# A change to a kernel

A Trainium2 kernel in raw Bass. Each change is traced through the code before it is run; then its result is given, and at the end why.

## The inputs

From the reference program:

~~~python
D_MODEL = 1024
BATCH = 1
SEQ = 1024
DEPTH = 1
DEC_BATCH = 8
DEC_SEQ = 4
PAST_LEN = 256
PAGE_SIZE = 128
SSM_WIDTH = D_MODEL // 2
SSM_GROUP_CH = 16
N_SSM_GROUPS = SSM_WIDTH // SSM_GROUP_CH
SSM_STATE = 64
HEAD_DIM = 64
HEADS_PER_GROUP = D_MODEL // 256
WINDOWS = (128, 512, 2048)
DILATIONS = (1, 4, 16)
N_ATTN_GROUPS = len(WINDOWS)
ATTN_QKV_WIDTH = N_ATTN_GROUPS * HEADS_PER_GROUP * HEAD_DIM
ATTN_OUT_WIDTH = HEADS_PER_GROUP * HEAD_DIM
IN_PROJ_WIDTH = SSM_WIDTH + 3 * ATTN_QKV_WIDTH
N_EXPERT_GROUPS = 4
EXPERTS_PER_GROUP = 8
N_EXPERTS = N_EXPERT_GROUPS * EXPERTS_PER_GROUP
TOP_K_IN_GROUP = 2
EXPERT_FF = D_MODEL // 4
RMS_EPS = 1e-6
NEG_INF = -1e30
kernel_name = "hybrid_s5_dilated_attn_hmoe_step"
~~~

The reference program's inputs, by name, type and shape:

~~~text
x_prompt: float32 [1, 1024, 1024]
x_sample: float32 [8, 4, 1024]
cache_k_w128: float32 [1, 8, 128, 4, 64]
cache_v_w128: float32 [1, 8, 128, 4, 64]
cache_k_w512: float32 [1, 8, 256, 4, 64]
cache_v_w512: float32 [1, 8, 256, 4, 64]
cache_k_w2048: float32 [1, 8, 256, 4, 64]
cache_v_w2048: float32 [1, 8, 256, 4, 64]
state_ssm_re: float32 [1, 8, 32, 64]
state_ssm_im: float32 [1, 8, 32, 64]
c_prompt: float32 [1, 1024]
c_sample: float32 [8, 1024]
w_ada: float32 [1, 1024, 6144]
b_ada: float32 [1, 6144]
g_norm_mix: float32 [1, 1024]
g_norm_ffn: float32 [1, 1024]
g_final: float32 [1024]
w_in: float32 [1, 1024, 2816]
ssm_a_re: float32 [1, 32, 64]
ssm_a_im: float32 [1, 32, 64]
ssm_b_re: float32 [1, 32, 64, 16]
ssm_b_im: float32 [1, 32, 64, 16]
ssm_c_re: float32 [1, 32, 16, 64]
ssm_c_im: float32 [1, 32, 16, 64]
ssm_log_step: float32 [1, 32]
ssm_d: float32 [1, 512]
w_glu: float32 [1, 512, 512]
w_br_ssm: float32 [1, 512, 1024]
w_br_attn: float32 [1, 256, 1024]
w_mgate: float32 [1, 1024, 2048]
b_mgate: float32 [1, 2048]
w_out: float32 [1, 1024, 1024]
w_router_grp: float32 [1, 1024, 4]
b_router_grp: float32 [1, 4]
w_router_exp: float32 [1, 1024, 32]
b_router_exp: float32 [1, 32]
w_exp_gate: float32 [1, 32, 1024, 256]
w_exp_up: float32 [1, 32, 1024, 256]
w_exp_down: float32 [1, 32, 256, 1024]
~~~

## The kernel

This version passes the check below. Parts that the changes do not touch are left out, as marked.

~~~python
import math
from contextlib import ExitStack
import numpy as np
import concourse.bass as bass
from concourse import mybir
ALU = mybir.AluOpType
ACT = mybir.ActivationFunctionType
AX = mybir.AxisListType
F32 = mybir.dt.float32
I32 = mybir.dt.int32
U32 = mybir.dt.uint32
P = 128
D = 1024
KT = D // P
SEQ = 1024
DEC_B, DEC_T = 8, 4
NS = DEC_B * DEC_T
N = SEQ + NS
TT = SEQ // P
NT = TT + 1
# ... lines 21 to 23 left out
GROUPS = 3
# ... lines 25 to 31 left out
NE, NG, EPG, FF = 32, 4, 8, 256
# ... lines 33 to 46 left out
WB = 256
# ... lines 48 to 51 left out
        self.sem, self.n = sem, 0
    def step(self, eng, ins):
        self.n += 1
        ins.then_inc(self.sem, 1)
        eng.wait_ge(self.sem, self.n)
def build(nc, I, O, scratch):
    ctx = ExitStack()
    with ctx:
        def sb(name, shape, dt=F32, stack=ctx):
            return stack.enter_context(nc.sbuf_tensor(name, shape, dt))
        front_sems = []
        def sem(name):
            if front_sems is not None:
                s = nc.alloc_semaphore(name)
                front_sems.append(s)
                return s
            return ctx.enter_context(nc.semaphore(name))
        ident = sb("ident", [P, P])
        band_mask = sb("band_mask", [P, 2 * P])
        pair_mask = sb("pair_mask", [P, P])
# ... lines 72 to 77 left out
        v_mem = sb("v_new", [P, 3 * WB])
# ... lines 79 to 82 left out
        big = sb("big", [P, 19584])
# ... lines 84 to 87 left out
        psum = ctx.enter_context(nc.psum_tensor("psum", [P, 8, 512], F32))
# ... lines 89 to 161 left out
        with ExitStack() as st:
# ... lines 163 to 212 left out
            with nc.Block() as block:
                @block.sync
                def _(sp):
# ... lines 216 to 218 left out
                    sp.dma_start(xr[0:NS, TT, :], I["x_sample"].rearrange("b t d -> (b t) d")).then_inc(s_xrow[1], 16)
                    for n, blk in enumerate(order):
                        if n >= RING:
# ... lines 222 to 224 left out
                            elif old in QK:
                                sp.wait_ge(s_pr, nth[QK.index(old), "P3"])
# ... lines 227 to 274 left out
                def _(pe):
# ... lines 276 to 281 left out
                    nc.tensor.transpose(bank[0][:, 256:336], p_rows[:, :], ident[0:80, 0:80]).then_inc(s_ct, 1)
# ... lines 283 to 425 left out
                    for n in range(order.index(("v", 0)), len(order)):
# ... lines 427 to 432 left out
                        if kind == "v":
                            for t in range(NT):
# ... lines 435 to 437 left out
                                if e in v_unit:
                                    pe.wait_ge(s_vt, v_unit.index(e) + 1)
# ... lines 440 to 470 left out
                def _(act):
# ... lines 472 to 481 left out
                    for part, tiles in enumerate((range(4), range(4, NT))):
# ... lines 483 to 487 left out
                        act.sem_inc(s_ssq, 1)
# ... lines 489 to 532 left out
                def _(dve):
# ... lines 534 to 543 left out
                    def copy_ada(b):
# ... lines 545 to 559 left out
                        if b % 4 == 3:
                            dve.sem_inc(s_vready, 1)
# ... lines 562 to 641 left out
                    dve.sem_inc(s_modv, 1)
# ... lines 643 to 655 left out
                    def modulate_samples():
# ... lines 657 to 659 left out
                        V.tensor_tensor(h_s, h_s, mod_t[:, 0:8, 1:9].unsqueeze(3).to_broadcast(per_seq), ALU.add).then_inc(s_hmd, 1)
# ... lines 661 to 752 left out
        with ExitStack() as st:
# ... lines 754 to 760 left out
            with nc.Block() as block:
# ... lines 762 to 788 left out
                def _(pe):
# ... lines 790 to 817 left out
                    def u_step(i):
# ... lines 819 to 832 left out
                        pe.wait_ge(s_uc, TT + half)
# ... lines 834 to 881 left out
                def _(dve):
                    V = nc.vector
                    for i in range(NU + 1):
                        if i < NU:
# ... lines 886 to 898 left out
                            V.tensor_reduce(o_sb[:, i % OB, :, HD].rearrange("p (k r) -> p r k", r=2),
                                            s_sb[:, i % 2, :, 0:w], AX.X, ALU.max, negate=True).then_inc(s_nm, 1)
                        if i < U_STEPS:
                            t, half = i // 2, i % 2
                            if t == TT:
                                dve.wait_ge(s_uu, TT + half + 1)
# ... lines 905 to 965 left out
                def _(sp):
# ... lines 967 to 972 left out
                    for u, (g, t) in enumerate(att):
# ... lines 974 to 977 left out
                        if u == 2 * TT:
                            sp.wait_ge(s_uu, TT)
# ... lines 980 to 1025 left out
        s_kc, s_vc = [sem(f"cache_k{g}_loaded") for g in range(GROUPS)], [sem(f"cache_v{g}_loaded") for g in range(GROUPS)]
# ... lines 1027 to 1051 left out
        with ExitStack() as st:
# ... lines 1053 to 1079 left out
            with nc.Block() as block:
# ... lines 1081 to 1143 left out
                def _(pe):
# ... lines 1145 to 1159 left out
                    T_.transpose(bank[3][:, 0:48], par_rows[:, :], ident[0:48, 0:48]).then_inc(s_pt4, 1)
# ... lines 1161 to 1170 left out
                    for g in range(GROUPS):
# ... lines 1172 to 1200 left out
                        nc.tensor.transpose(bank[1][0:NS, 256:256 + P], p2[:, DK[g]:DK[g] + NS], ident[:, :]).then_inc(s_ptp, 1)
                        fill(f"values{g}")
                        pe.wait_ge(s_pte, g + 1)
                        pe.wait_ge(s_vc[g], 16 * (KB[g] if g < 2 else 16))
# ... lines 1205 to 1228 left out
                def _(dve):
# ... lines 1230 to 1241 left out
                    V.tensor_copy(par_rows[32:48, :].rearrange("p (r s) -> p r s", r=2),
                                  ls[32:48, :].unsqueeze(2).to_broadcast([16, 2, SSM_S])).then_inc(s_dtr, 1)
# ... lines 1244 to 1250 left out
                    dve.sem_inc(s_a3, 1)
# ... lines 1252 to 1260 left out
                    dve.sem_inc(s_a3, 1)
# ... lines 1262 to 1266 left out
                    dve.sem_inc(s_cah, 1)
                    co, si, mag = sm[:, 7, :], sm[:, 8, :], sm[:, 5, :]
                    def powers():
# ... lines 1270 to 1283 left out
                        dve.sem_inc(s_pw, 1)
# ... lines 1285 to 1310 left out
                    bb_re, bb_im = (bb[:, i].unsqueeze(2).to_broadcast(sh4) for i in range(2))
# ... lines 1312 to 1332 left out
                    def e_table(stop):
# ... lines 1334 to 1339 left out
                        while e_width[0] < min(stop, NCH):
# ... lines 1341 to 1343 left out
                            cmul(e_re[:, :, w_:2 * w_], e_im[:, :, w_:2 * w_], e_re[:, :, 0:w_], e_im[:, :, 0:w_],
                                 turn_of[0][0].unsqueeze(2).to_broadcast(sh), turn_of[0][1].unsqueeze(2).to_broadcast(sh), t_)
# ... lines 1346 to 1349 left out
                    for g in range(GROUPS):
# ... lines 1351 to 1364 left out
                        V.tensor_reduce(d_sb[:, HD:HD + 1], s2[:, 0:wd], AX.X, ALU.max, negate=True).then_inc(s_nx, 1)
# ... lines 1366 to 1376 left out
                    V.memset(merge[1][:, TT - 5].rearrange("p g h d -> p (g h d)"), 1.0).then_inc(s_clr, 1)
# ... lines 1378 to 1380 left out
                    for m_, (_, t0, t1) in zip(merge, MERGE):
                        nm = m_[:, :, :, :, HD]
                        c.step(dve, V.tensor_reduce(lo[:, t0:t1, :], nm.rearrange("p t g h -> p t h g"), AX.X, ALU.min))
                        c.step(dve, V.tensor_tensor(small[0][:, t0:t1], nm, lo[:, t0:t1, :].unsqueeze(2).to_broadcast([P, t1 - t0, GROUPS, HEADS]),
                                                    ALU.subtract))
                    dve.sem_inc(s_dif, 1)
# ... lines 1387 to 1389 left out
                    c.step(dve, V.tensor_reduce(tm[:, :, :], small[0][:, :, :, :].rearrange("p t g h -> p t h g"), AX.X, ALU.add))
                    c.step(dve, V.reciprocal(tm[:, :, :], tm[:, :, :]))
                    c.step(dve, V.tensor_tensor(small[0][:, :, :, :], small[1][:, :, :, :],
                                                tm[:, :, :].unsqueeze(2).to_broadcast([P, NT, GROUPS, HEADS]), ALU.mult))
                    for m_, (_, t0, t1) in zip(merge, MERGE):
                        flat = m_.rearrange("p t g h d -> p (t g h) d")[:, :, 0:HD]
                        c.step(dve, V.tensor_tensor(flat, flat, small[0][:, t0:t1].rearrange("p t g h -> p (t g h)").unsqueeze(2)
# ... lines 1397 to 1400 left out
                    dve.sem_inc(s_mrg, 1)
# ... lines 1402 to 1474 left out
        s_lgt, s_lgc, s_lgst = (sem("late_gate_in_psum"), sem("late_gate_ready"), [sem(f"late_gate_stored{i}") for i in range(2)])
        with ExitStack() as st:
# ... lines 1477 to 1489 left out
            with nc.Block() as block:
# ... lines 1491 to 1534 left out
                def _(act):
                    A = nc.scalar
                    late_done = [0]
                    def late(n):
                        for i in range(late_done[0], late_done[0] + n):
# ... lines 1540 to 1543 left out
                            A.activation(g_late[:, i % 2, :], bank[LATE_BANK[i]][:, 0:CW], ACT.Identity, bias=prm_t[:, 64 + x:65 + x]).then_inc(s_lgc, 1)
                            act.wait_ge(s_lgc, i + 1)
# ... lines 1546 to 1595 left out
                def _(pe):
                    T_ = nc.tensor
                    late_done = [0]
                    def late(n):
                        for i in range(late_done[0], late_done[0] + n):
# ... lines 1601 to 1603 left out
                            if same:
                                pe.wait_ge(s_lgc, same[-1] + 1)
# ... lines 1606 to 1610 left out
                    for i in range(8):
                        if i >= 2:
                            pe.wait_ge(s_ue, i - 1)
                        for j in range(4):
                            m = T_.transpose(bank[i % 2][:, j * P:(j + 1) * P],
                                             u_rows[:, 4 * i + j, :, :].rearrange("p j c -> p (j c)"), ident[:, :])
                        m.then_inc(s_ut, 1)
                    def turn_u_samples():
                        pe.wait_ge(s_usl, 16 * 2 * DEC_T)
                        pe.wait_ge(s_ue, 7)
                        for g in range(SSM_G):
                            m = T_.transpose(bank[0][:, 16 * g:16 * g + 16], us[:, g, :, :].rearrange("p j c -> p (j c)"), ident[0:16, 0:16])
# ... lines 1623 to 1644 left out
                    def turn(n):
                        if n >= 2:
                            pe.wait_ge(s_we, n - 1)
                        for i, b_ in enumerate((ba_re, ba_im)):
                            m = T_.transpose(bank[4 + n % 2][:, i * P:(i + 1) * P], b_[:, n, :, :].rearrange("p j c -> p (j c)"), ident[:, :])
# ... lines 1650 to 1667 left out
                    def turn_y(ct):
                        pe.wait_ge(s_ye, ct + 1)
                        for x in (2 * ct, 2 * ct + 1):
                            if x >= 2:
                                pe.wait_ge(s_yte, x - 1)
                            for j in range(4):
                                m = T_.transpose(bank[6 + x % 2][:, j * P:(j + 1) * P],
                                                 y_rows[:, 4 * (x % 2) + j, 4 * ct:4 * ct + 4].rearrange("p n r c -> p (n r c)"), ident[:, :])
                            m.then_inc(s_yt, 1)
                    for q in range(4):
# ... lines 1678 to 1680 left out
                        if q == 1:
                            pe.wait_ge(s_lgc, 12 + SCAN_FILL)
# ... lines 1683 to 1716 left out
                    for ct in range(4):
                        for i in range(DEC_T):
                            m = T_.transpose(bank[2][:, (ct * DEC_T + i) * 8:(ct * DEC_T + i) * 8 + 8],
                                             ys[:, i, 4 * ct:4 * ct + 4].rearrange("p n r c -> p (n r c)"), ident[0:8, 0:8])
                    m.then_inc(s_yt, 1)
                    pe.wait_ge(s_fin, 1)
                    for i, v_ in enumerate((v_re, v_im)):
                        T_.transpose(bank[3][0:SP2, i * P:(i + 1) * P], v_[:, :, NCH], ident[:, :])
                    for i in range(2):
                        m = T_.transpose(bank[3][:, (2 + i) * P:(3 + i) * P], fs[:, i, :, :].rearrange("p b n -> p (b n)"), ident[:, :])
# ... lines 1727 to 1744 left out
                def _(dve):
# ... lines 1746 to 1762 left out
                    V.tensor_tensor(d_eye, d_row.rearrange("p (g c) -> p g c", g=SSM_G),
                                    ident[0:SSM_C, 0:SSM_C].unsqueeze(1).to_broadcast([SSM_C, SSM_G, SSM_C]), ALU.mult).then_inc(s_deye, 1)
# ... lines 1765 to 1769 left out
                    for q in range(4):
# ... lines 1771 to 1791 left out
                        dve.sem_inc(s_x, 1)
                    sh = [P, SP2, DEC_B]
                    a4r, a4i = (pw[:, i, DEC_T, :].unsqueeze(2).to_broadcast(sh) for i in range(2))
# ... lines 1795 to 1799 left out
                    dve.sem_inc(s_fin, 1)
# ... lines 1801 to 1828 left out
        x2 = h_t[:, 0:TT * D].rearrange("p (t d) -> p t d", t=TT)
        x2_s = big[0:NS, 6208:6208 + D]
        def x2_of(t):
            return x2[:, t, :] if t < TT else x2_s
# ... lines 1833 to 1894 left out
        row_bias = sb("router_bias", [P, NG + NE])
        limits = sb("expert_limits", [P, 3, NE])
        cap, first, over = (limits[:, i, :] for i in range(3))
        idx = sb("idx", [P, 1], I32)
# ... lines 1899 to 1909 stand in the diff
        ov_place = sb("overflow_place", [P, PAIRS, P])
        ov_block = sb("overflow_block", [P, PAIRS, 2, OVB])
        w_gu_sb = [sb(f"w_gate_up{i}", [P, KT * 2 * FF]) for i in range(2)]
        seq, tri, ones = band_mask[:, 0:P], band_mask[:, P:2 * P], pair_mask[:, :]
        w_r = dec_mask[1][:, :].rearrange("p (k e) -> p k e", k=KT)
# ... lines 1915 to 1925 left out
        l_gu, l_dn = w_gu[(NE - 1) % GSLOTS], w_dn[(NE - 1) % DSLOTS]
        lx, lx_t, ly, lsil, lhid, lhid_t = xg[1], x_t[1], y_e[1], sil[1], hid[1], hid_t[1]
# ... lines 1928 to 1941 left out
        logits = take(NT, NG + NE)
        gmax, gsum, vmin, l1, l2, e2, w1 = (take(W) for _ in range(7))
        eg, eq4, ohg = (take(W, NG) for _ in range(3))
        lsel, masked, eq8 = (take(W, EPG) for _ in range(3))
        oh = [take(W, EPG) for _ in range(2)]
        prod = take(W, NG, EPG)
        both, earlier = take(NT, NE), take(NT, NE)
        pos, full = take(W, NE), take(W, NE)
        picked = take(2, W, NE)
# ... lines 1951 to 1958 left out
        cnt, blocks, incl, start = (ovp[:, NE * i:NE * (i + 1)] for i in range(4))
# ... lines 1960 to 1962 left out
        ov_prod = ovp[:, 256:256 + NT * NE].rearrange("p (t e) -> p t e", t=NT)
        total = sb("members", [P, NE])
# ... lines 1965 to 1973 left out
        LAST = [(sum(CAP[:e + 1]) // CHUNK - 1) // 4 for e in range(NE - 1)]
# ... lines 1975 to 1977 left out
        s_ht5, s_hc5, s_lg, s_lgc = (sem("h2_t_in_psum"), sem("h2_t_copied"), sem("logits_in_psum"), sem("logits_ready"))
        s_h2s = [sem(f"h2_rows_stored{i}") for i in range(2)]
        s_io6, s_tri, s_shift, s_ex = sem("iotas_ready"), sem("triangle_ready"), sem("shifted_logits"), sem("exponentials")
# ... lines 1981 to 1993 left out
        s_lseen, s_lst = sem("loop_turn_seen"), sem("last_rows_stored")
# ... lines 1995 to 1999 left out
        s_lfl, s_rc8 = sem("loop_first_cleared"), sem("x3_root_inverted")
# ... lines 2001 to 2005 left out
        def load_gate_up(sp, e):
            i, _ = use_of(e, GSLOTS)
            for a, name in enumerate(("w_exp_gate", "w_exp_up")):
                sp.dma_start(w_gu[i][:, a].rearrange("p k f -> p (k f)"), I[name][0, e].rearrange("(p k) f -> p (k f)", p=P)).then_inc(s_wgu[i], 16)
        def load_down(sp, e):
# ... lines 2011 to 2018 stand in the diff
        s_add = sem("rows_added_by_vector")
# ... lines 2020 to 2026 stand in the diff
        def down_bank(b, f):
            return bank[4 + f] if b < ROUNDS - 1 else bank[(1, 7)[f]]
        PAIR = [psum[:, i:i + 2, :] for i in (0, 2, 6, 4)]
        sq8 = ring_all[:, 0:D]
# ... lines 2031 to 2036 stand in the diff
        with nc.Block() as block:
            @block.sync
            def _(sp):
# ... lines 2040 to 2042 left out
                for t in range(TT):
                    sp.dma_start(x2[:, t, :], I["x_prompt"][0, t * P:(t + 1) * P, :]).then_inc(s_xr5[min(t, 1)], 16)
                sp.dma_start(w_r[:, :, 0:NG], I["w_router_grp"][0].rearrange("(k p) e -> p k e", p=P)).then_inc(s_rt, 16)
                sp.dma_start(w_r[:, :, NG:NG + NE], I["w_router_exp"][0].rearrange("(k p) e -> p k e", p=P)).then_inc(s_rt, 16)
                sp.dma_start(x2_s, I["x_sample"].rearrange("b t d -> (b t) d")).then_inc(s_xs5, 16)
                sp.dma_start(row_bias[:, 0:NG], I["b_router_grp"].to_broadcast([P, NG])).then_inc(s_rb, 16)
                sp.dma_start(row_bias[:, NG:NG + NE], I["b_router_exp"].to_broadcast([P, NE])).then_inc(s_rb, 16)
                for i, v in enumerate(("gain2", "shift2")):
                    sp.dma_start(vec_cols[:, i, :], scratch["vector_p"][:, VEC_COL[v]:VEC_COL[v] + D].rearrange("o (k p) -> p (o k)", p=P),
                                 allow_slow_non_contiguous=True).then_inc(s_vc, 16)
                load_gate_up(sp, 0)
                load_down(sp, 0)
                sp.wait_ge(s_h2, 2)
                load_down(sp, 1)
# ... lines 2057 to 2073 stand in the diff
                        load_gate_up(sp, e + 1)
                    sp.wait_ge(s_dn, LAST[e - DSLOTS] + 1)
                    load_down(sp, e)
                sp.wait_ge(s_gup, LAST[NE - 1 - GSLOTS] + 1)
                sp.wait_ge(s_dn, LAST[NE - 1 - DSLOTS] + 1)
                turns = loop_turns(sp)
                with sp.Fori(0, turns) as n:
                    e = sp.value_load(blk_i[0:1, bass.ds(n, 1)], min_val=0, max_val=NE - 1)
# ... lines 2082 to 2087 left out
                    for t in ADD_ORDER:
                        for rows, s_rows, row0 in ((gr, s_fa, 0), (gs, s_fb, TOKENS)):
                            sp.dma_start(rows[t][0:rows_of(t), :], scratch["expert_rows"][row0 + t * P:row0 + t * P + rows_of(t), :]).then_inc(s_rows[t], 16)
                    sp.wait_ge(s_ldn, n + 1)
                    for a, t in enumerate(ADD_ORDER):
                        sp.wait_ge(s_y8, NT * n + a + 1)
                        dst = O["y_p"][0, t * P:(t + 1) * P, :] if t < TT else O["y_s"].rearrange("b t d -> (b t) d")
                        sp.dma_start(dst, gr[t][0:rows_of(t), :]).then_inc(s_os8, 16)
                    sp.wait_ge(s_os8, 16 * NT * n + 16 * NT)
                    sp.sem_inc(s_lseen, 1)
            @block.gpsimd
            def _(pool):
# ... lines 2100 to 2106 left out
                c.step(pool, G.memset(ones, 1.0))
                G.affine_select(out=tri, in_=tri, compare_op=ALU.is_gt, fill=0.0, base=0,
                                pattern=[[1, P]], channel_multiplier=-1).then_inc(s_tri, 1)
# ... lines 2110 to 2141 left out
                def loop_block(n, column):
# ... lines 2143 to 2147 left out
                    pool.sem_inc(s_lseen, 1)
# ... lines 2149 to 2152 left out
                    pool.sem_inc(s_lseen, 1)
# ... lines 2154 to 2159 left out
            def _(pe):
# ... lines 2161 to 2187 left out
                def turn_h2(i):
# ... lines 2189 to 2192 left out
                    for k in range(KT):
                        m = T_.transpose(bank[4 + k // 4][:, (k % 4) * P:(k % 4) * P + r], h2_row[i % 2][0:r, k * P:(k + 1) * P], ident[0:r, 0:r])
                    m.then_inc(s_ht5, 1)
                def route(i):
                    r = rows_of(TILES[i])
                    pe.wait_ge(s_hc5, i + 1)
                    if i == 0:
# ... lines 2200 to 2216 stand in the diff
                    for k in range(4 * f, 4 * f + 4):
                        m = T_.transpose(bank[4 + f][:, (k % 4) * P:(k % 4 + 1) * P], x2[:, TILES[NT - 1], k * P:(k + 1) * P], ident[:, :])
                    m.then_inc(s_ht5, 1)
                def route_last():
                    pe.wait_ge(s_wrs, 1)
                    pe.wait_ge(s_lgc, NT - 1)
# ... lines 2223 to 2237 left out
                def rank(g):
                    a, b = PARTS[g]
                    pe.wait_ge(s_cnt, g + 1)
                    if g == 0:
                        pe.wait_ge(s_tri, 1)
                    f = "p t e -> p (t e)"
                    T_.matmul(RANK[g], tri, both[:, a:b, :].rearrange(f), start=True, stop=False)
                    T_.matmul(RANK[g], ones, earlier[:, a:b, :].rearrange(f), start=False, stop=True).then_inc(s_rank, 1)
# ... lines 2246 to 2252 left out
                for i in range(NT):
# ... lines 2254 to 2265 left out
                        turn_h2(i - 1)
                    if i != 2:
                        out_block(i, 2)
# ... lines 2269 to 2275 stand in the diff
                    if i == 6:
                        rank(0)
                    if i == 7:
# ... lines 2279 to 2284 left out
                def turn_x(b):
# ... lines 2286 to 2289 left out
                    for k in range(KT):
                        m = T_.transpose(bank[2 + k // 4][:, (k % 4) * P:(k % 4 + 1) * P], xg[i][:, k:D:KT], ident[:, :])
# ... lines 2292 to 2310 left out
                def turn_hid(b):
# ... lines 2312 to 2314 left out
                    for k in range(2):
                        m = T_.transpose(bank[6][:, k * P:(k + 1) * P], hid[b % 2][:, k * P:(k + 1) * P], ident[:, :])
# ... lines 2317 to 2336 left out
                def members():
                    pe.wait_ge(s_map, 2)
                    T_.matmul(MEMBERS, ones, total[:, :], start=True, stop=True).then_inc(s_rank, 1)
# ... lines 2340 to 2353 left out
                def turn_loop_x(n):
                    pe.wait_ge(s_lxg, 16 * (n + 1))
                    for k in range(KT):
                        m = T_.transpose(bank[2 + k // 4][:, (k % 4) * P:(k % 4 + 1) * P], lx[:, k:D:KT], ident[:, :])
# ... lines 2358 to 2363 left out
                with pe.Fori(0, turns) as n:
# ... lines 2365 to 2370 left out
                    for k in range(2):
                        m = T_.transpose(bank[6][:, k * P:(k + 1) * P], lhid[:, k * P:(k + 1) * P], ident[:, :])
# ... lines 2373 to 2375 left out
                    pe.wait_ge(s_dna, ROUNDS)
                    pe.wait_ge(s_dnd, ROUNDS)
                    for f in range(2):
# ... lines 2379 to 2391 stand in the diff
                                pe.sem_inc(s_lseen, 1)
                                for f in range(2):
                                    m = T_.matmul(PAIR[a % 4][0:r, f, :], ident_first[0:r, 0:r], rows[t][0:r, 512 * f:512 * (f + 1)],
# ... lines 2395 to 2398 left out
                    pe.sem_inc(s_lseen, 1)
            @block.scalar
            def _(act):
# ... lines 2402 to 2409 left out
                def copy_h2(i):
                    r = rows_of(TILES[i])
                    act.wait_ge(s_ht5, i + 1)
# ... lines 2413 to 2416 left out
                def copy_last(f):
                    act.wait_ge(s_ht5, NT + f)
# ... lines 2419 to 2472 left out
                with act.Fori(0, turns) as n:
                    act.wait_ge(s_lgu, n + 1)
                    A.activation(lsil, bank[0][:, 0:FF], ACT.Silu).then_inc(s_lsil, 1)
                    act.sem_inc(s_lseen, 1)
                    A.activation(spare[:, 0:1], spare[:, 1:2], ACT.Sqrt)
                    for a, t in enumerate(ADD_ORDER):
# ... lines 2479 to 2487 left out
            def _(dve):
# ... lines 2489 to 2493 left out
                def red(out, in_, op):
                    c.step(dve, V.tensor_reduce(out, in_, AX.X, op))
# ... lines 2496 to 2504 left out
                for e in (NE - 2, NE - 1):
                    c.step(dve, V.memset(cap[:, e:e + 1], float(CAP[e])))
                c.step(dve, V.tensor_scalar(first, seq[:, 0:NE], float(FIRST[1]), None, ALU.mult))
# ... lines 2508 to 2511 left out
                dve.sem_inc(s_lhid, 1)
                def tile(i):
                    t = TILES[i]
                    r = rows_of(t)
                    rows_ = row_p if t < TT else row_s
# ... lines 2517 to 2521 left out
                    if i == 2:
                        dve.wait_ge(s_xr5[1], 16 * (TT - 1))
                    if t == TT:
                        dve.wait_ge(s_xs5, 16)
                    h2 = h2_row[i % 2][0:r, :]
                    if i >= 2:
                        dve.wait_ge(s_h2s[i % 2], 16 * (i // 2))
                        dve.wait_ge(s_ht5, i - 1)
                    if t == TT:
# ... lines 2531 to 2547 left out
                def last_half(f):
                    i, t, at = NT - 1, TILES[NT - 1], last_halves[f]
                    h2 = h2_row[i % 2]
                    if f == 0:
                        dve.wait_ge(s_h2s[i % 2], 16 * (i // 2))
                        dve.wait_ge(s_ht5, i - 1)
# ... lines 2554 to 2565 left out
                    dve.wait_ge(s_rt5, NT)
                    V.reciprocal(ss5[:, t:t + 1], ss5[:, t:t + 1]).then_inc(s_rc5, 1)
                def scale_router():
# ... lines 2569 to 2574 stand in the diff
                def take_last_logits():
                    t = TILES[NT - 1]
                    dve.wait_ge(s_lg, NT)
                    dve.wait_ge(s_rc5, 1)
                    dve.wait_ge(s_slc, 1)
                    V.scalar_tensor_tensor(out=logits[:, NT - 1, :], in0=LAST_LOGITS, scalar=ss5[:, t:t + 1], in1=shift_logits[:, :],
                                           op0=ALU.mult, op1=ALU.add).then_inc(s_lgc, 1)
                def take_logits(i):
# ... lines 2583 to 2586 left out
                    V.tensor_tensor(logits[0:r, i, :], bank[6][0:r, 0:NG + NE], row_bias[0:r, :], ALU.add).then_inc(s_lgc, 1)
                def choose(g):
                    a, b = PARTS[g]
                    n = b - a
                    dve.wait_ge(s_lgc, b)
# ... lines 2592 to 2594 left out
                    def wide(v, w):
                        return v[:, 0:n].unsqueeze(2).to_broadcast([P, n, w])
                    def first_of(out, values, best, eq, w):
                        tt(eq[:, 0:n], values, wide(best, w), ALU.is_equal)
                        c.step(dve, V.scalar_tensor_tensor(out=eq[:, 0:n], in0=eq[:, 0:n], scalar=-64.0,
                                                           in1=seq[:, 0:w].unsqueeze(1).to_broadcast([P, n, w]), op0=ALU.mult, op1=ALU.add))
                        red(vmin[:, 0:n], eq[:, 0:n], ALU.min)
                        tt(out[:, 0:n], eq[:, 0:n], wide(vmin, w), ALU.is_equal)
                    lg, le = logits[:, a:b, 0:NG], logits[:, a:b, NG:NG + NE]
                    by_group = [P, n, NG, EPG]
                    red(gmax[:, 0:n], lg, ALU.max)
                    first_of(ohg, lg, gmax, eq4, NG)
                    tt(prod[:, 0:n], le.rearrange("p t (g k) -> p t g k", g=NG), ohg[:, 0:n].unsqueeze(3).to_broadcast(by_group), ALU.mult)
# ... lines 2608 to 2613 left out
                    for k in range(2):
                        tt(mem[:, k, a:b, :].rearrange("p t (g k) -> p t g k", g=NG), ohg[:, 0:n].unsqueeze(3).to_broadcast(by_group),
                           oh[k][:, 0:n].unsqueeze(2).to_broadcast(by_group), ALU.mult)
                    if TT in TILES[a:b]:
                        x = TILES.index(TT)
# ... lines 2619 to 2623 left out
                    dve.sem_inc(s_cnt, 1)
                    tt(eg[:, 0:n], lg, wide(gmax, NG), ALU.subtract)
                    tt(e2[:, 0:n], l2[:, 0:n], l1[:, 0:n], ALU.subtract)
                    dve.sem_inc(s_shift, 1)
# ... lines 2628 to 2639 left out
                def select(g):
# ... lines 2641 to 2643 left out
                    ranks = RANK[g].rearrange("p (t e) -> p t e", e=NE)
                    by_expert = [P, n, NE]
                    tt(full[:, 0:n], ranks, cap.unsqueeze(1).to_broadcast(by_expert), ALU.is_ge)
                    tt(pos[:, 0:n], ranks, first.unsqueeze(1).to_broadcast(by_expert), ALU.add)
# ... lines 2648 to 2651 left out
                    if TT in TILES[a:b]:
                        x = TILES.index(TT)
# ... lines 2654 to 2661 left out
                    tt(at_place[:, 0:2 * n], seq.unsqueeze(1).to_broadcast(sh), place[:, 1, 0:2 * n].unsqueeze(2).to_broadcast(sh), ALU.is_equal)
                    sh = [P, 2 * n, ROUNDS]
                    tt(in_block[:, 0:2 * n, 1], seq[:, 0:ROUNDS].unsqueeze(1).to_broadcast(sh), place[:, 0, 0:2 * n].unsqueeze(2).to_broadcast(sh), ALU.is_equal)
                    for k in range(2):
                        half = in_block[:, k * n:(k + 1) * n]
                        tt(half[:, :, 0], half[:, :, 1], ids[k][:, a:b].unsqueeze(2).to_broadcast([P, n, ROUNDS]), ALU.mult)
                        if g < 2:
                            tt(half[:, :, 1], half[:, :, 1], w_top[:, k, a:b].unsqueeze(2).to_broadcast([P, n, ROUNDS]), ALU.mult)
                    dve.sem_inc(s_sel, 1)
                def weights_of_last():
                    a, b = PARTS[2]
                    n = b - a
                    for k in range(2):
                        half = in_block[:, k * n:(k + 1) * n, 1]
                        tt(half, half, w_top[:, k, a:b].unsqueeze(2).to_broadcast([P, n, ROUNDS]), ALU.mult)
                    dve.sem_inc(s_sel, 1)
                for i in range(NT):
# ... lines 2679 to 2682 left out
                        weigh(1)
                        select(1)
                        last_half(1)
# ... lines 2686 to 2693 stand in the diff
                        weigh(0)
                        select(0)
                    if i == 7:
# ... lines 2697 to 2710 left out
                slot_gate = v_mem[:, 0:512]
                of_prompt, of_sample = v_mem[:, 512:512 + ROUNDS], v_mem[:, 640:640 + ROUNDS]
# ... lines 2713 to 2716 left out
                def overflow_blocks():
# ... lines 2718 to 2723 left out
                    c.step(dve, V.tensor_scalar(blocks[:, NE - 1:NE], blocks[:, NE - 1:NE], 1.0, None, ALU.max))
                    c.step(dve, V.tensor_tensor_scan(incl, ones[:, 0:NE], blocks, 0.0, ALU.mult, ALU.add))
                    for q in range(0, OVB, 8):
                        n = min(8, OVB - q)
                        part = cmp_[:, 0:n * NE].rearrange("p (b e) -> p b e", e=NE)
                        tt(part, incl[0:1, :].unsqueeze(1).to_broadcast([1, n, NE]),
                           seq[0:1, q:q + n].unsqueeze(2).to_broadcast([1, n, NE]), ALU.is_le)
                        red(blk_f[:, q:q + n], part, ALU.add)
                    c.step(dve, V.tensor_scalar(blk_f[:, 0:OVB], blk_f[:, 0:OVB], float(NE - 1), None, ALU.min))
                    c.step(dve, V.tensor_copy(blk_f[:, OVB:OVB + 1], incl[0:1, NE - 1:NE]))
                    c.step(dve, V.tensor_copy(blk_i[:, :], blk_f))
                    dve.sem_inc(s_blk, 1)
                    tt(start, incl, blocks, ALU.subtract)
                    c.step(dve, V.scalar_tensor_tensor(out=start, in0=start, scalar=float(P), in1=over, op0=ALU.mult, op1=ALU.add))
                def overflow_slots():
                    for k in range(2):
                        tt(ov_prod, mem[:, k], start.unsqueeze(1).to_broadcast([P, NT, NE]), ALU.mult)
# ... lines 2741 to 2755 left out
                def overflow_batch(q):
# ... lines 2757 to 2760 left out
                    tt(ov_place[:, :, :], seq.unsqueeze(1).to_broadcast(sh), ov_at[:, 1, s].unsqueeze(2).to_broadcast(sh), ALU.is_equal)
                    sh = [P, PAIRS, OVB]
                    tt(ov_block[:, :, 1, :], seq[:, ROUNDS:NBLK].unsqueeze(1).to_broadcast(sh), ov_at[:, 0, s].unsqueeze(2).to_broadcast(sh), ALU.is_equal)
# ... lines 2764 to 2768 left out
                    dve.sem_inc(s_ovb, 1)
# ... lines 2770 to 2807 left out
                    if b == 6:
                        overflow_map()
                copy_down(ROUNDS - 1)
# ... lines 2811 to 2817 stand in the diff
                    V.tensor_scalar(loop_rel[:, :], tile_first[:, :], loop_tok[:, 0:1], None, ALU.add).then_inc(s_lprep, 1)
                    V.tensor_scalar(loop_is[:, 0:1], loop_tok[:, 0:1], float(SEQ), None, ALU.is_lt).then_inc(s_lprep, 1)
                    V.tensor_scalar(loop_is[:, 1:2], loop_tok[:, 0:1], float(SEQ), None, ALU.is_ge).then_inc(s_lprep, 1)
                    dve.wait_ge(s_lprep, 5 * n + 3)
                    V.tensor_tensor(loop_at, seq.unsqueeze(1).to_broadcast([P, NT, P]), loop_rel[:, :].unsqueeze(2).to_broadcast([P, NT, P]),
# ... lines 2823 to 2830 left out
                    def add_rows(t):
                        for i, (rows, s_rows) in enumerate(((gr, s_fa), (gs, s_fb))):
                            dve.wait_ge(s_rows[t], 16 * n + 16)
                            V.scalar_tensor_tensor(out=x2[:, t, :], in0=rows[t], scalar=loop_first[:, 0:1], in1=x2[:, t, :],
                                                   op0=ALU.mult, op1=ALU.add).then_inc(s_add, 1)
                            dve.wait_ge(s_add, 2 * len(BY_VECTOR) * n + 2 * BY_VECTOR.index(t) + i + 1)
                    add_rows(BY_VECTOR[0])
                    dve.wait_ge(s_ldn, n + 1)
                    V.tensor_tensor(ly.rearrange("p (f c) -> p f c", f=2), PAIR[3], loop_gate.rearrange("p (f c) -> p f c", f=2),
                                    ALU.mult).then_inc(s_ly, 1)
                    def add_loop(a):
                        t = ADD_ORDER[a]
                        r = rows_of(t)
                        rows, x3 = PAIR[a % 4][0:r], halves(x2_of(t)[0:r, :])
                        dve.wait_ge(s_lrp, NT * n + a + 1)
                        if t == TT:
# ... lines 2847 to 2849 left out
                        else:
                            V.tensor_tensor(x3, x3, rows, ALU.add).then_inc(s_lad, 1)
                            dve.wait_ge(s_lad, NT * n + a + 1)
# ... lines 2853 to 2860 stand in the diff
                            v = rows_of(u)
                            dve.wait_ge(s_rt8, NT * n + a)
                            V.reciprocal(ss8[0:v, u:u + 1], ss8[0:v, u:u + 1]).then_inc(s_rc8, 1)
                            if a == 1:
                                dve.wait_ge(s_gf, 16)
                            dve.wait_ge(s_rc8, NT * n + a)
                            V.scalar_tensor_tensor(out=gr[u][0:v, :], in0=x2_of(u)[0:v, :], scalar=ss8[0:v, u:u + 1], in1=g_row[0:v, :],
                                                   op0=ALU.mult, op1=ALU.mult).then_inc(s_y8, 1)
# ... lines 2869 to 2875 stand in the diff
        ("pk1", (1, 1, 512, HEADS, HD)), ("pv1", (1, 1, 512, HEADS, HD)),
        ("pk2", (1, 1, 1024, HEADS, HD)), ("pv2", (1, 1, 1024, HEADS, HD)),
        ("p_re", (1, 1, SSM_G, SSM_S)), ("p_im", (1, 1, SSM_G, SSM_S)),
# ... lines 2879 to 2901 left out
~~~

## The check

Each version is built for the chip and then run in the instruction-level simulator with its race detector on. The run must end, and the outputs must be finite and agree with the reference within bounds. A version can fail by a data race, a semaphore race, a deadlock, NaN or inf, wrong values, a read of memory that it has not written, or a refusal by the build. The simulator fills memory that was never written with NaN and refuses most reads of bytes that still belong to an earlier tile.

## Change 1, to the kernel above

~~~diff
--- before.py
+++ after.py
@@ -1899,11 +1899,13 @@
         lw, loop_tok = sb("loop_weight", [P, 1]), sb("loop_token", [P, 1])
         w_rs = v_mem[:, 0:KT * (NG + NE)].rearrange("p (k e) -> p k e", k=KT)
         vec_cols = v_mem[:, 320:320 + 2 * KT].rearrange("p (i k) -> p i k", i=2)
-        shift_logits = v_mem[:, 384:384 + NG + NE]
+        shift_logits, shift_part = v_mem[:, 336:336 + NG + NE], v_mem[:, 384:384 + NG + NE]
+        shift_prod = v_mem[:, 448:448 + KT * (NG + NE)].rearrange("p (k e) -> p k e", k=KT)
         x2_last_t = big[:, 11328:12352].rearrange("p (k n) -> p k n", k=KT)
         SHIFT_LOGITS, LAST_LOGITS = bank[6][:, 128:128 + NG + NE], bank[6][:, 192:192 + NG + NE]
         s_vc, s_wrs, s_slg, s_slc = (sem("vector_columns_loaded"), sem("router_scaled"), sem("shift_logits_in_psum"),
                                      sem("shift_logits_ready"))
+        s_shp = sem("shift_products_summed")
         s_rc5, s_lhg, s_lhr, s_lh2 = (sem("last_root_inverted"), sem("last_h2_gained"), sem("last_h2_normed"), sem("last_h2_ready"))
         ss_half, s_half5 = sb("ss_of_first_half", [P, 1]), sem("first_half_of_last_tile_in_psum")
         PAIRS = 6
@@ -2011,8 +2013,8 @@
             i, _ = use_of(e, DSLOTS)
             sp.dma_start(w_dn[i], I["w_exp_down"][0, e].rearrange("(k p) f -> p k f", p=P)).then_inc(s_wdn[i], 16)
         AHEAD = 3
-        ADD_ORDER = [0, TT, 1, 2, 3, 4, 5, 6, 7]
-        BY_VECTOR, BY_PRODUCT = (0, 1, 3, 5), (TT, 2, 4, 6, 7)
+        ADD_ORDER = [0, 1, TT, 2, 3, 4, 5, 6, 7]
+        BY_VECTOR, BY_PRODUCT = (0, 1, 3, 5), (2, 4, 6, 7)
         s_gf, s_mx, s_sq8, s_rt8, s_y8, s_os8 = (sem("g_final_loaded"), sem("x3_ready"), sem("x3_squares"), sem("x3_root"),
                                                  sem("y_ready"), sem("y_stored"))
         s_fa, s_fb = [sem(f"first_rows{t}_loaded") for t in range(NT)], [sem(f"second_rows{t}_loaded") for t in range(NT)]
@@ -2020,7 +2022,7 @@
         gr = ([ring_all[:, 4096 + 1024 * t:5120 + 1024 * t] for t in range(4)] + [big[:, 12864 + 1024 * t:13888 + 1024 * t] for t in range(4)]
               + [big[:, 0:1024]])
         gs = ([w_gu_sb[1][:, 1024 * t:1024 * (t + 1)] for t in range(4)] + [big[:, 4160 + 1024 * t:5184 + 1024 * t] for t in range(2)]
-              + [big[:, 7232 + 1024 * t:8256 + 1024 * t] for t in range(2)] + [big[:, 1024:2048]])
+              + [big[:, 7232 + 1024 * t:8256 + 1024 * t] for t in range(2)] + [gr[TT][NS:2 * NS, :]])
         loop_gate, loop_at = w_gu_sb[0][:, 0:D], w_gu_sb[0][:, D:D + NT * P].rearrange("p (t n) -> p t n", t=NT)
         tile_first, loop_rel, loop_is = (sb(name, [P, NT]) for name in ("first_of_tile", "loop_token_in_tile", "loop_is_prompt"))
         eps = sb("epsilon", [P, 1])
@@ -2031,6 +2033,7 @@
         ss8 = sb("ss8", [P, NT])
         loop_first = sb("loop_is_first_turn", [P, 1])
         ident_first = sb("identity_in_first_turn", [P, P])
+        ident_pair = sb("two_identities_in_first_turn", [2 * NS, NS])
         g_row = row_p["gate1"]
         def halves(x):
             return x.rearrange("p (f c) -> p f c", f=2)
@@ -2057,17 +2060,16 @@
                 sp.wait_ge(s_op5, NT)
                 load_gate_up(sp, 1)
                 load_gate_up(sp, 2)
+                load_gate_up(sp, 3)
                 sp.wait_ge(s_h2s[0], 16 * 5)
                 sp.wait_ge(s_h2s[1], 16 * 4)
-                sp.wait_ge(s_ht5, NT + 1)
-                load_down(sp, 2)
-                load_gate_up(sp, 3)
                 sp.wait_ge(s_lg, NT)
-                load_down(sp, 3)
                 sp.wait_ge(s_tp, len(PARTS) + 1)
                 sp.wait_ge(s_xg[0], 16)
                 sp.wait_ge(s_xg[1], 16)
+                load_down(sp, 2)
                 load_gate_up(sp, 4)
+                load_down(sp, 3)
                 for e in range(4, NE - 1):
                     if e + 1 < NE - 1:
                         sp.wait_ge(s_gup, LAST[e + 1 - GSLOTS] + 1)
@@ -2200,17 +2202,15 @@
                         pe.wait_ge(s_rt, 32)
                     if i >= 1:
                         pe.wait_ge(s_lgc, i)
-                    if i == 3:
+                    if i == 4:
                         pe.wait_ge(s_slc, 1)
                     for k in range(KT):
                         m = T_.matmul(bank[6][0:r, 0:NG + NE], h2_t[:, k, 0:r], w_r[:, k, :], start=(k == 0), stop=(k == KT - 1))
                     m.then_inc(s_lg, 1)
                 def shift_logits_product():
-                    pe.wait_ge(s_vc, 32)
-                    pe.wait_ge(s_lgc, 2)
-                    for k in range(KT):
-                        m = T_.matmul(SHIFT_LOGITS, vec_cols[:, 1, k:k + 1].to_broadcast([P, P]), w_r[:, k, :], start=(k == 0), stop=(k == KT - 1))
-                    m.then_inc(s_slg, 1)
+                    pe.wait_ge(s_shp, 1)
+                    pe.wait_ge(s_lgc, 3)
+                    T_.matmul(SHIFT_LOGITS, ones, shift_part[:, :], start=True, stop=True).then_inc(s_slg, 1)
                 def turn_last(f):
                     pe.wait_ge(s_hc5, NT - 1)
                     pe.wait_ge(s_x2, NT + f)
@@ -2269,7 +2269,7 @@
                     out_block(i, 3)
                     if i == NT - 1:
                         turn_last(0)
-                    if i == 3:
+                    if i == 4:
                         shift_logits_product()
                     if i >= 2:
                         route(i - 1)
@@ -2379,13 +2379,19 @@
                         for k in range(2):
                             m = T_.matmul(bank[4 + f], turned(lhid_t)[:, k, :], l_dn[:, k, f * 512:(f + 1) * 512], start=(k == 0), stop=(k == 1))
                     m.then_inc(s_ldn, 1)
+                    out_s = PAIR[ADD_ORDER.index(TT) % 4]
+                    for s_rows in (s_fa, s_fb):
+                        pe.wait_ge(s_rows[TT], 16 * n + 16)
+                    pe.sem_inc(s_lseen, 1)
+                    for f in range(2):
+                        T_.matmul(out_s[0:NS, f, :], ident_pair[:, :], big[0:2 * NS, 512 * f:512 * (f + 1)], start=True, stop=False)
                     pe.wait_ge(s_ly, n + 1)
                     for a, t in enumerate(ADD_ORDER):
                         if a >= 4:
                             pe.wait_ge(s_lad, NT * n + a - 3)
                         r = rows_of(t)
                         for f in range(2):
-                            m = T_.matmul(PAIR[a % 4][0:r, f, :], loop_at[:, t, 0:r], ly[:, 512 * f:512 * (f + 1)], start=True, stop=t in BY_VECTOR)
+                            m = T_.matmul(PAIR[a % 4][0:r, f, :], loop_at[:, t, 0:r], ly[:, 512 * f:512 * (f + 1)], start=t != TT, stop=t not in BY_PRODUCT)
                         if t in BY_PRODUCT:
                             for rows, s_rows in ((gr, s_fa), (gs, s_fb)):
                                 pe.wait_ge(s_rows[t], 16 * n + 16)
@@ -2569,6 +2575,8 @@
                     dve.wait_ge(s_rt, 32)
                     dve.wait_ge(s_vc, 32)
                     V.tensor_tensor(w_rs[:, :, :], w_r, vec_cols[:, 0, :].unsqueeze(2).to_broadcast([P, KT, NG + NE]), ALU.mult).then_inc(s_wrs, 1)
+                    c.step(dve, V.tensor_tensor(shift_prod, w_r, vec_cols[:, 1, :].unsqueeze(2).to_broadcast([P, KT, NG + NE]), ALU.mult))
+                    V.tensor_reduce(shift_part[:, :], shift_prod.rearrange("p k e -> p e k"), AX.X, ALU.add).then_inc(s_shp, 1)
                 def take_shift_logits():
                     dve.wait_ge(s_slg, 1)
                     V.tensor_tensor(shift_logits[:, :], SHIFT_LOGITS, row_bias[:, :], ALU.add).then_inc(s_slc, 1)
@@ -2686,8 +2694,9 @@
                     if i >= 1:
                         take_logits(i - 1)
                     if i == 3:
+                        scale_router()
+                    if i == 4:
                         take_shift_logits()
-                        scale_router()
                     if i == 5:
                         choose(0)
                     if i == 6:
@@ -2811,7 +2820,8 @@
                 dve.wait_ge(s_yst[1], 16 * (ROUNDS // 2))
                 V.memset(loop_first[:, :], 1.0).then_inc(s_lfl, 1)
                 V.tensor_copy(ident_first[:, :], ident[:, :]).then_inc(s_lfl, 1)
-                dve.wait_ge(s_lfl, 2)
+                V.tensor_tensor(ident_pair[:, :], ident[0:2 * NS, 0:NS], ident[0:2 * NS, NS:2 * NS], ALU.add).then_inc(s_lfl, 1)
+                dve.wait_ge(s_lfl, 3)
                 turns = loop_turns(dve)
                 with dve.Fori(0, turns) as n:
                     dve.wait_ge(s_lix, 3 * n + 3)
@@ -2853,8 +2863,8 @@
                             dve.sem_inc(s_mx, 1)
                     for a in range(NT + 1):
                         if a < NT:
-                            if ADD_ORDER[a] in BY_VECTOR[1:]:
-                                add_rows(ADD_ORDER[a])
+                            if a + 1 < NT and ADD_ORDER[a + 1] in BY_VECTOR:
+                                add_rows(ADD_ORDER[a + 1])
                             add_loop(a)
                         if a >= 1:
                             u = ADD_ORDER[a - 1]
@@ -2869,7 +2879,8 @@
                     dve.wait_ge(s_y8, NT * n + NT)
                     V.memset(loop_first[:, :], 0.0).then_inc(s_lfl, 1)
                     V.memset(ident_first[:, :], 0.0).then_inc(s_lfl, 1)
-                    dve.wait_ge(s_lfl, 2 * n + 4)
+                    V.memset(ident_pair[:, :], 0.0).then_inc(s_lfl, 1)
+                    dve.wait_ge(s_lfl, 3 * n + 6)
                     dve.sem_inc(s_lseen, 1)
 _OUT = [("y_p", (1, SEQ, D)), ("y_s", (DEC_B, DEC_T, D)),
         ("pk0", (1, 1, 128, HEADS, HD)), ("pv0", (1, 1, 128, HEADS, HD)),
~~~

### Trace

1. Hunks in order.
   - `shift_logits` moves to `v_mem` 336:372. New `shift_part` is 384:420 and `shift_prod` is 448:736. New semaphore `s_shp`.
   - `ADD_ORDER` puts TT third, and TT leaves `BY_PRODUCT`.
   - `gs[TT]` becomes rows 32:64 of `gr[TT]`.
   - New `ident_pair` [64, 32].
   - SP: `load_gate_up(sp, 3)` moves earlier, `load_down` 2 and 3 move later, and the wait `s_ht5, NT + 1` goes.
   - PE: the shift product is one matmul with `ones`, in trip 4.
   - PE loop: an early `ident_pair` matmul, with start/stop flags altered.
   - DVE: shift product and sum in `scale_router`; trips 3 and 4 reordered.
   - DVE: `ident_pair` set and cleared, `s_lfl` steps by three, `add_rows` runs one place earlier.

2. `v_mem` layout. It has 3 * 256 = 768 columns. `w_rs` is 0:288, `vec_cols` 320:336, `shift_logits` 336:372, `shift_part` 384:420, `shift_prod` 448:448+8*36 = 736. These are disjoint and in range. `slot_gate`, `of_prompt` and `of_sample` reuse the columns, and are named only after the tile loop.

3. Shift arithmetic. `shift_prod` holds w_r[p,k,e]*shift[p,k], and the reduce over k gives `shift_part`[p,e]. A product with all-ones [128,128] sums the partitions and repeats the sum on every output row, as the broadcast stationary did. `c.step` makes DVE wait for the product before the reduce, and the reduce raises `s_shp`. Values agree.

4. Bank 6. Can the shift matmul meet a DVE read?
   - PE trip 4 waits `s_shp` 1 and `s_lgc` 3, so `take_logits(2)` has finished with bank 6. `route(3)` follows, also needing `s_lgc` 3.
   - DVE trip 4 runs `take_logits(3)` and then `take_shift_logits`.
   - `take_logits` waits on `s_lg` in an omitted line. PE's next bank 6 matmul is `route(4)`, which waits `s_lgc` 4 and now `s_slc` 1.
   - `route(3)`'s `first_mm` clears bits, not data (the Trainium skill, PSUM page), so SHIFT_LOGITS survives.
   - No cycle: `scale_router` in DVE trip 3 needs `s_rt`, `s_vc` and route(2), all earlier.

5. Who writes `ones` before this product? Pool does: `c.step(pool, G.memset(ones, 1.0))`, followed by `affine_select` raising `s_tri`. PE waits `s_tri` only in `rank(0)`, at trip 6. The product at trip 4 waits `s_shp` and `s_lgc`, both raised by DVE. Is DVE ordered after the memset?
   - DVE `tile(2)` waits `s_h2s[0]` 16, a DMA store of h2 rows.
   - SP's printed list holds no such store and only two or three lines of it are omitted, so Pool or ACT issues it.
   - If Pool issues it after its setup, the `c.step` wait precedes it and the chain reaches `s_shp`. If ACT does, no printed line links them.
   - The deciding lines (2110 to 2141, and ACT's) are left out. This stays the main exposure; no printed line proves the race.

6. SP loads.
   - `load_down` 2 and 3 now come after `s_lg` NT, `s_tp` and both `s_xg`, which is later than before. The dropped `s_ht5` NT + 1 is covered: the last logits follow both `turn_last` halves on PE.
   - `load_gate_up(sp, 3)` now precedes the `s_h2s` waits. Its slot's address is in omitted lines, so an overlap with h2 rows cannot be read here.
   - For a deadlock: `load_gate_up(4)` already waited on the same gathers, and the gathers need no down weights.

7. Loop pair matmul.
   - `ident_pair` = ident[0:64,0:32] + ident[0:64,32:64], so row k has its one at column k mod 32. With moving `big[0:64]` it yields gr + gs for 32 samples.
   - Rows 0:32 arrive under `s_fa[TT]`, rows 32:64 under `s_fb[TT]`; PE waits both at 16n+16. All 64 rows are written before the read.
   - Operands start at partition 0, N is 512, and K = 64, M = 32: legal.

8. Target banks. The index of TT is 2, so PAIR[2], banks 6 and 7.
   - Bank 6 held the hid transposes. The down matmuls just before use `lhid_t`, copied out of them.
   - Bank 7 held the last round's down half, and `pe.wait_ge(s_dna, ROUNDS)` and `s_dnd` precede.
   - In turn n+1, DVE's reads at a = 2 and a = 6 of turn n come before the end-of-turn work.
   - Place a = 2 uses start False and stop True; places 0 and 1 write banks 0 to 3. Nothing reopens banks 6 or 7 between, so the sum accumulates. Place 6 starts after `s_lad` 3, which is place 2's read.

9. `ident_pair` is read before the `s_ly` wait; is its write ordered?
   - Setup raises `s_lfl` to 3 and DVE waits 3 before the loop. At the end of turn n, three memsets give 3n+6, waited.
   - PE reaches the pair matmul after transposing `lhid`, a product of PSUM values and `lsil` that falls in DVE's omitted loop lines.
   - The turn's clear follows `s_y8` NT, hence `s_lrp` of TT, hence the pair matmul: MATMULs complete in order (the Trainium skill, TensorE page). That closes the WAR too.

10. `add_rows` by hand. Before the loop: tile 0. a=0 takes 1, a=3 takes 3, a=5 takes 5; the others take none. The order 0,1,3,5 matches the `BY_VECTOR.index` counts: 2, 4, 6, 8 per turn. Each precedes its own `add_loop`. TT adds no vector rows and no product rows, so its rows count once.

11. Reuse of `gr[TT]`. DVE overwrites rows 0:32 with the output only after `s_lrp` for TT, past PE's read. SP reloads after `s_os8`. `s_lseen` gets 9 PE increments instead of 10; no printed line waits on it.

12. Weighing. The loop rewrite and bank 6 order close on printed lines. The riskiest new access is PE's read of `ones`, with no direct wait on `s_tri`; it is held by `s_shp` through DVE's `s_h2s` wait if Pool issues the row stores. Second is gate-up slot 3. Neither fault is shown by printed code, so the forecast leans to a pass, with a data race as the alternative.

Verdict before the run: it passes the check (chance of passing: 64 in 100).

### Result

The version failed with a data race.

~~~text
RaceCondition: Single-core race (core 0)
READ(pair_mask) without proper synchronization with prior op WRITE(pair_mask) which is Pool instruction #99, but this READ is only synchronized with Pool instructions through #97.
Prior Instruction I-6771 :  PL Memset wait:S[pool_chain6]>=1 out=[dt.float32@pair_mask_set:[[128, 128], [1, 128]]] mode=Const constant=1065353216  update:S[pool_chain6]++1
Current Instruction I-7455 :  PE Matmult wait:S[logits_ready]>=3 out=[dt.float32@psum_set+3200:[[4096, 128], [1, 36]]] in=[dt.float32@v_new_set+384:[[768, 128], [1, 36]], dt.float32@pair_mask_set:[[128, 128], [1, 128]]] start_tensor_calc=True stop_tensor_calc=True tile_size=(128, 128) tile_position=(0, 0)  update:S[shift_logits_in_psum]++1
~~~

## Trying a fix

Step 5 found this fault. The READ is the product of `ones` (`pair_mask`) and `v_new_set+384`, `shift_part`, and the unordered WRITE is `G.memset(ones, 1.0)`, Pool #99. `s_shp` and `s_lgc` 3 carry Pool only through #97. The product needs `s_tri`, whose `affine_select` follows the memset's `c.step` wait.

~~~diff
--- before.py
+++ after.py
@@ -2209,4 +2209,5 @@
                     m.then_inc(s_lg, 1)
                 def shift_logits_product():
+                    pe.wait_ge(s_tri, 1)
                     pe.wait_ge(s_shp, 1)
                     pe.wait_ge(s_lgc, 3)
~~~

The wait puts PE behind `affine_select`, and Pool starts that only after the memset has finished, so the read of `ones` is ordered. `s_tri` still rises once and `rank(0)` waits for the same count. Pool's printed setup needs nothing from the product, so a deadlock is unlikely. The remaining risk is a fault hidden behind this one: gate-up slot 3, loaded earlier, or the pair matmul's order after `ident_pair`, both resting on left-out lines. Chance of passing: 71 in 100.

The patched version passed the check.

The patched version passed, which confirms the order of the read after the memset; it was not run on a chip. The patch cures the fault and keeps the single product in trip 4. PE may now wait there for Pool's `affine_select` as well, though the product reads `ones` and `shift_part` and not `tri`. The forecast's doubts about gate-up slot 3 and `ident_pair` rest on left-out lines, as it says; the check found neither at fault.

## Why change 1 failed

The rule comes from the language: engines are unsynchronized, and a cross-engine dependency needs a wait. Before the change the shift product read `vec_cols` and `w_r`, not `ones`, and the printed rank products read `ones` behind `if g == 0: pe.wait_ge(s_tri, 1)`, at trip 6. The Trainium skill's GPSIMD page lets an instruction complete only when its writes have landed on all eight cores.

A chip is exposed too: a late memset leaves older `pair_mask` data in the sum and gives wrong shift logits. How often is not run.

The trace in hindsight. Step 5 found the right pair and said "PE waits `s_tri` only in `rank(0)`, at trip 6". It kept this as "the main exposure" but set against it a condition, "If Pool issues it after its setup, the `c.step` wait precedes it". Neither the issuer of the row stores nor their place after the memset was established, and the run refutes the chain as cover.

The printed code pointed the other way. `shift_logits_product` had two waits, both on DVE semaphores; no printed DVE line waits on `s_tri`; and the first printed reader of `ones` on PE carries its own `s_tri` wait. A new read two trips ahead of that wait had no printed edge to its writer. Step 12 then weighed an unproved chain as cover.

Step 11's 9 against 10 counts only the increments at the row waits. The later printed `pe.sem_inc(s_lseen, 1)` makes at least 10 against 11, which does not affect the failure. Step 5's "only two or three lines of it are omitted" is also a miscount: SP's block leaves out lines 2040 to 2042 and 2082 to 2087, nine in all, of which the last six stand in the later loop. Step 12's "close on printed lines" overstates steps 4 and 9, which each lean on an omitted line. The early load into gate-up slot 3, doubted in step 6, stands unchanged in the patched version, which passed.

To carry over. When a change makes an engine read a tile that another engine writes, earlier than its first existing reader on that engine, find the wait that guarded that reader and check that it, or another chain of waits that leads back to the write, comes before the new read.
